# A change to a kernel

A Trainium2 kernel in Tile for eight cores. Each change is traced through the code before it is run; then its result is given, and at the end why.

## The inputs

From the reference program:

~~~python
D_MODEL = 1024
BATCH = 1
SEQ = 256
DEPTH = 2
CTX_LEN = 256
GRID_W = 64
ATTN_WIDTH = D_MODEL // 2
RWKV_WIDTH = D_MODEL - ATTN_WIDTH
ATTN_QK_DIM = 64
ATTN_V_DIM = 2 * ATTN_QK_DIM
ATTN_HEADS = ATTN_WIDTH // ATTN_V_DIM
ROPE_THETA = 10000.0
Q_BLOCK = 128
SUBLN_EPS = 1e-5
RWKV_HEAD = 64
RWKV_HEADS = RWKV_WIDTH // RWKV_HEAD
DECAY_LORA = 32
AAA_LORA = 32
MV_LORA = 32
GATE_LORA = 96
LNX_EPS = 64e-5
IN_SIZES = (ATTN_WIDTH, ATTN_WIDTH, ATTN_WIDTH,
            RWKV_WIDTH, RWKV_WIDTH, RWKV_WIDTH,
            2 * DECAY_LORA, 2 * AAA_LORA, GATE_LORA)
N_IN = sum(IN_SIZES)
D_FF = 2816
N_EXPERTS = 8
TOP_K = 2
D_FF_EXPERT = 3584
NORM_EPS = 1e-6
kernel_name = "hybrid_diffattn_rwkv7_moe_dit"
~~~

The reference program's inputs, by name, type and shape, before any split over the cores:

~~~text
x: bfloat16 [1, 256, 1024]
c: bfloat16 [1, 1024]
ctx: bfloat16 [1, 256, 1024]
c_ctx: bfloat16 [1024]
ada_w: bfloat16 [2, 1024, 6144]
ada_b: bfloat16 [2, 6144]
norm1_g: bfloat16 [2, 1024]
norm2_g: bfloat16 [2, 1024]
w_in: bfloat16 [2, 1024, 3296]
w_out: bfloat16 [2, 1024, 1024]
diff_lambda: bfloat16 [2, 4, 64]
subln_g: bfloat16 [2, 128]
rwkv_mu: bfloat16 [2, 3, 2, 512]
rwkv_w0: bfloat16 [2, 2, 512]
rwkv_w2: bfloat16 [2, 2, 32, 512]
rwkv_a0: bfloat16 [2, 2, 512]
rwkv_a2: bfloat16 [2, 2, 32, 512]
rwkv_v0: bfloat16 [1, 512]
rwkv_v1: bfloat16 [1, 512, 32]
rwkv_v2: bfloat16 [1, 32, 512]
rwkv_g2: bfloat16 [2, 96, 512]
rwkv_k_k: bfloat16 [2, 512]
rwkv_k_a: bfloat16 [2, 512]
rwkv_r_k: bfloat16 [2, 512]
lnx_w: bfloat16 [2, 512]
lnx_b: bfloat16 [2, 512]
ffn_w1: bfloat16 [1, 1024, 2816]
ffn_w3: bfloat16 [1, 1024, 2816]
ffn_w2: bfloat16 [1, 2816, 1024]
router_w: bfloat16 [1, 1024, 8]
exp_w1: bfloat16 [1, 8, 1024, 3584]
exp_w3: bfloat16 [1, 8, 1024, 3584]
exp_w2: bfloat16 [1, 8, 3584, 1024]
final_g: bfloat16 [1024]
~~~

## The kernel

This version passes the check below. Parts that the changes do not touch are left out, as marked.

~~~python
import contextlib
import math
import ml_dtypes
import numpy as np
import concourse.bass as bass
from concourse import mybir
BF = mybir.dt.bfloat16
HF = mybir.dt.float16
F32 = mybir.dt.float32
F32R = mybir.dt.float32r
I32 = mybir.dt.int32
A = mybir.AluOpType
F = mybir.ActivationFunctionType
AX = mybir.AxisListType
CAPS = (*range(88, 177, 8), 192, 208, 256)
GROUPS = [list(range(8))]
KAPPA = -math.exp(-0.5)
HEADS8 = ("core_a", "core_b", "hbm")
def input_shard_spec():
    s = HEADS8
    return {
        "rwkv_w0": (None, None, s),
# ... lines 23 to 40 left out
def _tables():
    p = np.arange(128)
    P, Q = np.meshgrid(p, p, indexing="ij")
# ... lines 44 to 72 left out
    row, col = (t // 64).astype(np.float32), (t % 64).astype(np.float32)
# ... lines 74 to 76 left out
    f32t = np.concatenate([np.tile(cos, (2, 1)), np.tile(sin, (2, 1))], axis=1)
    return bft.astype(ml_dtypes.bfloat16), f32t.astype(np.float32), ident.astype(ml_dtypes.bfloat16)
def kernel(tc, ins, outs):
    with tc.block(schedule_with_timeline_sim=True):
        Kernel(tc, ins, outs).run()
class Kernel:
    def __init__(self, tc, ins, outs):
        self.tc, self.nc, self.ins, self.out = tc, tc.nc, ins, outs[0]
        self.n = 0
        self.stack = contextlib.ExitStack()
        self.tanhs, self.lnset, self.lnlast = [], None, None
    def T(self, pool, shape, dt, tag, bufs=None):
        self.n += 1
        key = (getattr(pool, "name", id(pool)), tag)
        kw = {} if bufs is None else {"bufs": bufs}
        return pool.tile(list(shape), dt, name=f"{tag}_{self.n}", tag=tag, **kw)
    def PS(self, tag, shape=(128, 512), dt=F32, bufs=None):
        bufs = {"n0": 3, "n1": 3, "g": 4}.get(tag, bufs)
        return self.T(self.psum, shape, dt, tag, bufs)
    def exchange(self, pairs, **kw):
        tc = self.tc
        with tc.collective(replica_groups=GROUPS, shared_outs=[o for o, _ in pairs], sems=len(pairs)) as cc:
            incs = [cc.remote_dma_broadcast_einops(o, i, remote_sem=s, **kw) for s, (o, i) in zip(cc.sems, pairs)]
            for s, inc, (o, _) in zip(cc.sems, incs, pairs):
                cc.wait_inc(s, inc, acquire=[o])
    def gather(self, *pairs):
        self.exchange(pairs, repeat="R p f -> S p R f")
    def a2a(self, *pairs):
        self.exchange(pairs, rearrange="R P S F -> S P R F")
    def warm(self, n, after, tag="pj"):
        ps = self.PS(tag)
        for j in range(n):
            i = self.nc.tensor.matmul(ps[:], lhsT=self.onesb[:], rhs=self.mfull, start=j == 0, stop=j == n - 1)
            if j == 0:
                self.nosync(i, *after)
    def nosync(self, later, *earlier):
        for e in earlier:
            if e is not None:
                self.after(later, e, sync=False)
    def logexp(self):
        i = self.nc.scalar.preload_act_table_set("natural_log_exp_and_others")
        self.nosync(i, *self.tanhs)
        self.tanhs = []
        self.lnset = i
    def tanh(self, out, in_, **kw):
        i = self.nc.scalar.activation(out=out, in_=in_, func=F.Tanh, **kw)
        self.tanhs.append(i)
        if self.lnlast is not None:
            self.nosync(i, self.lnlast)
        return i
    def rsqrt(self, out, in_, scale, eps):
        bias = 0.0 if eps is None else self.eps[eps][: out.shape[0], :]
        i = self.nc.scalar.activation(out=out, in_=in_, func=F.Ln, scale=scale, bias=bias)
        self.nosync(i, self.lnset)
        self.lnlast = self.nc.scalar.activation(out=out, in_=out, func=F.Exp, scale=-0.5)
    def run(self):
        tc = self.tc
        with tc.sbuf_pool(name="per", bufs=1) as per:
            self.per = per
            pscm = tc.psum_pool(name="ps", bufs=2)
            self.psum = pscm.__enter__()
            with tc.sbuf_pool(name="ffn", bufs=1) as self.ffnp:
                with tc.sbuf_pool(name="l0", bufs=1) as self.wp:
                    adap = tc.sbuf_pool(name="adap", bufs=1, side="right")
                    self.adap = adap.__enter__()
                    with tc.sbuf_pool(name="emb", bufs=1) as self.emb:
                        self.setup()
                    def between():
                        self.own_tokens()
                        yield
                        yield from self.setup2()
                        adap.__exit__(None, None, None)
                        self.wl1 = self.enter(tc.sbuf_pool(name="wl1", bufs=1, side="right"))
                        self.layer1_tiles()
                    with tc.sbuf_pool(name="o0", bufs=1) as op:
                        with tc.sbuf_pool(name="m0", bufs=1) as pool:
                            self.mixer(0, pool, op, between)
                        self.mixer_out(0, op)
                self.ewp = self.enter(tc.sbuf_pool(name="ewp", bufs=1, side="right"))
                self.layer0()
            with tc.sbuf_pool(name="o1", bufs=1) as op:
                with tc.sbuf_pool(name="m1", bufs=1, reuse_waits="tile") as pool:
                    H1 = self.norm_gather(pool, 1, 0, 64, "h1")
                    self.h = lambda k, s: H1[k // 4][:, :, k % 4, 32 * s : 32 * s + 32]
                    self.hall = lambda k: H1[k // 4][:, :, k % 4, :].rearrange("p r (s t) -> p s r t", s=2)
                    self.mixer(1, pool, op)
                with tc.sbuf_pool(name="moe", bufs=1, reuse_waits="tile") as self.mp:
                    self.moe_buffers()
                    self.mixer_out(1, op)
                    H3 = self.norm_gather(self.mp, 1, 1, 32, "h3")
                    pscm.__exit__(None, None, None)
                    with tc.psum_pool(name="mps", bufs=1, reuse_waits="tile") as self.psum:
                        self.moe(H3)
                    with tc.psum_pool(name="fps", bufs=1, reuse_waits="tile") as self.psum:
                        self.combine()
            self.stack.close()
    def enter(self, cm):
        return self.stack.enter_context(cm)
    def load(self, out, in_, after=None):
        i = self.nc.sync.dma_start(out=out, in_=in_)
        if after is not None:
            self.after(i, after)
        return i
    def after(self, later, earlier, sync=True):
        cls = mybir.DependencyClass.Sync if sync else mybir.DependencyClass.NoSync
        info = mybir.DependencyInfo(cls, mybir.DependencyReason.DATA)
        self.tc.add_manual_dep(later.ins, earlier.ins.name, info, reason="paced load")
    def setup(self):
        nc, ins, per, wp = self.nc, self.ins, self.per, self.wp
        T = self.T
# ... lines 187 to 226 left out
        id2 = T(per, [128, 64], F32, "id2")
# ... lines 228 to 241 left out
        self.onesr, self.onesb, self.idf, self.idh, self.id2 = onesr, onesb, idf[:], idh, id2[:]
# ... lines 243 to 259 left out
        M = T(per, [128, 2, 6, 8, 2], F32, "M")
        self.M = M
# ... lines 262 to 318 left out
        nc.scalar.copy(out=ph[0:64, :], in_=pb[:, 0:19])
        nc.scalar.copy(out=ph[64:128, :], in_=pb[:, 0:19])
# ... lines 321 to 340 left out
    def diags(self, l, pool):
        nc, T, der, ph = self.nc, self.T, self.der, self.ph
        for j in (1, 2, 0):
            t = T(pool, [128, 3, 128], HF, f"mixd{l}{j}")
            c = 6 * l + 2 * j
            for i, co in enumerate((der[:, 3 * l + j : 3 * l + j + 1], ph[:, c : c + 1], ph[:, c + 1 : c + 2])):
                x = (nc.gpsimd if l else nc.vector).tensor_scalar(out=t[:, i, :], in0=self.idh[:], scalar1=co, scalar2=None, op0=A.mult)
                if l:
                    self.nosync(x, self.bhlast)
            self.mixd[l, j] = t
    def setup2(self):
        nc, ins, per, wp, T = self.nc, self.ins, self.per, self.wp, self.T
        v = nc.vector
        sc, ada, wvr, v1, ab, pc, M = self.sc, self.ada, self.wvr, self.v1, self.put_ab, self.pc, self.M
        dl = T(self.adap, [128, 2, 2, 2, 64], BF, "dl")
        li = [0.8 - 0.6 * math.exp(-0.3 * l) for l in range(2)]
        nc.gpsimd.dma_start(out=dl[:].rearrange("p l a b n -> p (l a b n)"), in_=ins["diff_lambda"].rearrange("l a n -> (l a n)").unsqueeze(0).to_broadcast([128, 512]))
        dm = T(self.adap, [128, 2, 2, 64], F32, "dm")
        nc.gpsimd.tensor_tensor(out=dm[:].rearrange("p l a n -> p (l a) n"), in0=dl[:, :, :, 0, :].rearrange("p l a n -> p (l a) n"), in1=dl[:, :, :, 1, :].rearrange("p l a n -> p (l a) n"), op=A.mult)
        ls = T(self.adap, [128, 4], F32, "ls")
        red = v.tensor_reduce(out=ls[:], in_=dm[:].rearrange("p l a n -> p (l a) n"), axis=AX.X, op=A.add)
        self.after(red, self.hlast, sync=False)
        nc.scalar.activation(out=ls[:], in_=ls[:], func=F.Exp)
        nlam = T(per, [128, 2], F32, "nlam")
# ... lines 365 to 384 left out
        for j, co in enumerate((c0v[:], mv[:, 0, :], mv[:, 1, :])):
            nc.gpsimd.tensor_tensor(out=dv[:, :, 32 * j : 32 * j + 32], in0=v1[:], in1=co.unsqueeze(2).to_broadcast([128, 4, 32]), op=A.mult)
        wvt = T(self.adap, [128, 4, 128], BF, "wvt")
        tp = self.PS("pj", (128, 512), BF)
        for q in range(4):
            nc.tensor.transpose(tp[:, q * 128 : q * 128 + 128], wvr[:, q * 128 : q * 128 + 128], self.idb)
        nc.scalar.copy(out=wvt[:].rearrange("p q n -> p (q n)"), in_=tp[:])
        ep = self.PS("pj")
        for q in range(4):
            nc.tensor.matmul(ep[:, 0:96], lhsT=wvt[:, q, :], rhs=dv[:, q, :], start=q == 0, stop=q == 3)
        nc.scalar.copy(out=pay2[:, 20:68].bitcast(HF), in_=ep[:, 0:96])
        yield
        self.gather((rc2[:], pay2[:]))
        for j in range(4):
            v.tensor_tensor(
                out=M[:, 0, 2:6].rearrange("p t k s -> p (t k) s").rearrange("p (r j) s -> p r j s", j=4)[:, :, j, :],
                in0=rc2[:, :, 2 * j : 2 * j + 2],
                in1=ab[:, 16:48].rearrange("p (r j) -> p r j", j=4)[:, :, j].unsqueeze(2).to_broadcast([128, 8, 2]),
                op=A.add,
            )
        for j in range(6):
            v.tensor_tensor(
                out=M[:, 1].rearrange("p t k s -> p (t k) s").rearrange("p (r j) s -> p r j s", j=6)[:, :, j, :],
                in0=rc2[:, :, 8 + 2 * j : 10 + 2 * j],
                in1=ab[:, 48:96].rearrange("p (r j) -> p r j", j=6)[:, :, j].unsqueeze(2).to_broadcast([128, 8, 2]),
                op=A.add,
            )
        em = T(self.per, [128, 8, 96], HF, "em")
        nc.gpsimd.tensor_copy(out=em[:], in_=rc2[:, :, 20:68].bitcast(HF))
        self.em = em
        self.coef(0, 1)
        self.coef(1, 0)
        self.coef(1, 1)
    def layer1_tiles(self):
        self.win.append(self.T(self.wl1, [128, 8, 800], BF, "win1"))
        self.wo.append(self.T(self.wl1, [128, 8, 1024], BF, "wo1"))
    def load_layer1(self, gate):
        self.load_win(self.wl1, 1, gate, gate, self.win[1])[1]()
    def load_wout1(self, gate):
        self.load(self.wo[1][:], self.ins["w_out"][1].rearrange("(k p) n -> p k n", p=128), gate)
    def expert_prefetch(self):
        self.ew = [self.ins[f"exp_w{i}"][0, 0] for i in (1, 3, 2)]
        self.wt = [self.T(self.ewp, [128, 4096], BF, f"ew{j}") for j in range(8)]
    def chunk_loads(self, lo, hi, gate):
        for j in range(lo, hi):
            self.chunk_load(j, j, gate)
    def moe_buffers(self):
        self.wt += [self.T(self.mp, [128, 4096], BF, f"ew{j}") for j in range(8, 12)]
    def chunk(self, j, slot):
        w = self.wt[slot][:]
        return w.rearrange("p (k n) -> p k n", k=4 if j % 3 == 2 else 8)
    def chunk_load(self, j, slot, gate=None, k=slice(None)):
        f, w = divmod(j, 3)
        src = self.ew[w]
        src = src[f * 512 : f * 512 + 512, :] if w == 2 else src[:, f * 512 : f * 512 + 512]
        self.load(self.chunk(j, slot)[:, k, :], src.rearrange("(k p) n -> p k n", p=128)[:, k, :], gate)
    def coef(self, l, which):
        nc = self.nc
        M, g = self.M, (self.g1, self.g2)[which]
        a = self.T(self.per, [128, 8, 2], F32, f"coef{l}{which}")
        nc.vector.tensor_scalar(out=a[:], in0=M[:, l, 3 * which + 1], scalar1=1.0, scalar2=None, op0=A.add)
        i = nc.vector.tensor_tensor(out=a[:], in0=a[:], in1=g[:, 8 * l : 8 * l + 8].unsqueeze(2).to_broadcast([128, 8, 2]), op=A.mult)
        self.AB[l, which] = (a, M[:, l, 3 * which])
        return i
    def modmm(self, sc, ada, t0, nt, dst):
        nc = self.nc
        ps = self.PS("pj")
        for j in range(nt):
            for k in range(8):
                nc.tensor.matmul(ps[:, 4 * j : 4 * j + 4], lhsT=ada[:, k, (t0 + j) * 128 : (t0 + j + 1) * 128], rhs=sc[:, k, :], start=k == 0, stop=k == 7)
        st = self.T(self.per, [128, 12, 4], F32, "mst", 2)
        nc.vector.tensor_copy(out=st[:, 0:nt, :].rearrange("p t c -> p (t c)"), in_=ps[:, 0 : 4 * nt])
        return nc.vector.tensor_tensor(out=dst.rearrange("p (t s) -> p t s", s=2), in0=st[:, 0:nt, 0:2], in1=st[:, 0:nt, 2:4], op=A.add)
    def load_win(self, pool, l, a1=None, a2=None, w=None):
        W = self.ins["w_in"][l].rearrange("(k p) n -> p k n", p=128)
        pid, half = self.pid, self.half
        w = w or self.T(pool, [128, 8, 800], BF, f"win{l}")
        G = W[:, :, 0:3072].rearrange("p k (g n) -> p k g n", n=512)
        self.load(w[:, :, 448:672], W[:, :, 3072:3296], a1)
# ... lines 464 to 466 left out
        def rest():
            self.nc.gpsimd.tensor_copy(out=w[:, :, 320:384], in_=w[:, :, 256:320])
            self.nc.gpsimd.tensor_copy(out=w[:, :, 192:256], in_=w[:, :, 128:192])
        return w, rest
    def load_head_small(self, l):
        nc, ins, per, T = self.nc, self.ins, self.per, self.T
        g = nc.gpsimd.dma_start
        if l == 0:
            self.lora, self.gw, self.lnx = [], [], []
        t = T(per, [128, 256], BF, f"lora{l}")
        nc.gpsimd.memset(t[:], 0.0)
        for d in range(2):
            g(out=t[32 * d : 32 * d + 32, 64 * d : 64 * d + 64], in_=ins["rwkv_w2"][l, d])
            g(out=t[64 + 32 * d : 96 + 32 * d, 128 + 64 * d : 192 + 64 * d], in_=ins["rwkv_a2"][l, d])
        self.lora.append(t)
        t = T(per, [96, 64], BF, f"gw{l}")
        g(out=t[:], in_=ins["rwkv_g2"][l])
        self.gw.append(t)
        t = T(per, [128, 2, 64], BF, f"lnx{l}")
        g(out=t[:, 0, :], in_=ins["lnx_w"][l].unsqueeze(0).to_broadcast([128, 64]))
        g(out=t[:, 1, :], in_=ins["lnx_b"][l].unsqueeze(0).to_broadcast([128, 64]))
        self.lnx.append(t)
        if l == 0:
            self.BD = T(per, [128, 8, 128], HF, "BDb")
            nc.gpsimd.memset(self.BD[:], 0.0)
            self.vfirst = T(per, [128, 256], F32, "vfirst")
            return
        v2 = T(per, [96, 64], BF, "v2")
        for j in range(3):
            g(out=v2[32 * j : 32 * j + 32, :], in_=ins["rwkv_v2"][0])
        self.v2 = v2
    def embed(self, xall):
        nc, wp, T = self.nc, self.wp, self.T
        ss = T(self.emb, [128, 4], F32, "ss")
        for i in range(4):
            junk = T(self.emb, [128, 1024], BF, "junk", 2)
            if i % 2:
# ... lines 504 to 525 left out
        for k in range(8):
            for s in range(2):
# ... lines 528 to 531 left out
                else:
                    x = nc.vector.tensor_scalar(out=o, in0=i, scalar1=a_, scalar2=b_, op0=A.mult, op1=A.add)
                    first = first or x
                    self.hlast = x
        self.h = lambda k, s: hT[:, k, s, :]
        self.hall = lambda k: hT[:, k].rearrange("p s t -> p (s t)")
        return first
    def own_tokens(self):
        nc, T, pid = self.nc, self.T, self.pid
        xown = self.xown
        X = T(self.per, [128, 8, 64], F32, "X")
        tp = self.PS("pj", (128, 8, 64), BF)
        for k in range(8):
            nc.tensor.transpose(tp[:, k, :], xown[:, k * 128 : k * 128 + 128], self.idb[0:64, 0:64])
        nc.scalar.copy(out=X[:], in_=tp[:])
        self.X = X
    def proj(self, l, c0, m, lo=0, halves=False, tag="pj"):
        nc = self.nc
        ps = self.PS(tag)
# ... lines 551 to 560 left out
    def proj2(self, l, c0):
        ps = self.PS("pj")
        w = self.win[l]
        for k in range(8):
            self.nc.tensor.matmul(ps[:], lhsT=w[:, k, c0 : c0 + 128], rhs=self.hall(k), start=k == 0, stop=k == 7)
            if k == 3:
                yield
        return ps
    def attn_proj(self, l, st):
        nc, wk, T = self.nc, self.sk, self.T
        v = nc.vector
        ps = yield from self.proj2(l, 0)
        if l == 0:
            nc.scalar.copy(out=st["qT"][:, 0:256], in_=ps[0:64, 0:256])
        nc.scalar.copy(out=st["kT"][:, 0:256], in_=ps[64:128, 0:256])
        qk = T(wk, [128, 256], HF, "qk")
        nc.scalar.copy(out=qk[:], in_=ps[:, 256:512])
# ... lines 578 to 584 left out
        nc.gpsimd.tensor_tensor(out=st["kT"][:, 256:512], in0=t1[64:128], in1=t2[64:128], op=A.add)
# ... lines 586 to 588 left out
        nc.scalar.copy(out=vT[:], in_=vp[:])
# ... lines 590 to 593 left out
        nc.scalar.copy(out=st["V"][:], in_=tp[:])
        yield
    def attn(self, l, st, s, snd):
        nc, wk, T = self.nc, self.sk, self.T
        v = nc.vector
# ... lines 599 to 622 left out
                nc.tensor.matmul(op[:, 0:128], lhsT=st["V"][:, j, :], rhs=pt[:, j * 128 : j * 128 + 128], start=j == 0, stop=j == nk - 1)
            nc.scalar.copy(out=snd[:, 4 * i : 4 * i + 4, off : off + 32], in_=op[:, 0:128].rearrange("p (r t) -> p r t", t=32))
            yield
    def mix(self, pool, ps, l, j, lo=0, hi=512, tag="pj"):
        nc = self.nc
        x = self.T(pool, [128, 512], HF, "mx")
        nc.scalar.copy(out=x[:, lo:hi], in_=ps[:, lo:hi])
        o = self.PS(tag)
        d = self.mixd[l, j]
        nc.tensor.matmul(o[:, lo:hi], lhsT=d[:, 0, :], rhs=x[:, lo:hi], start=True, stop=False)
        for c in range(lo, hi, 256):
            nc.tensor.matmul(o[:, c + 1 : c + 256], lhsT=d[:, 1, :], rhs=x[:, c : c + 255], start=False, stop=False)
            nc.tensor.matmul(o[:, c : c + 255], lhsT=d[:, 2, :], rhs=x[:, c + 1 : c + 256], start=False, stop=c + 256 >= hi)
        return o
    def sigmoid(self, out, in_, bias=0.0):
        act = self.nc.scalar.activation
        i = act(out=out, in_=in_, func=F.Exp, scale=-1.0, bias=bias)
        self.nosync(i, self.lnset)
        act(out=out, in_=out, func=F.Ln, bias=1.0)
        self.lnlast = act(out=out, in_=out, func=F.Exp, scale=-1.0)
    def rwkv_prep(self, l, R):
        nc, wk, T = self.nc, self.wk, self.T
        v, ph, der = nc.vector, self.ph, self.der
        g = nc.gpsimd
        def W(tag, dt=F32, rows=128, n=512):
            return T(wk if tag in keep else self.pk, [rows, n], dt, tag, 1)
        keep = {"bT", "kT_", "bh", "kh", "ah", "kd", "At", "Rr", "e2"}
        mm = nc.tensor.matmul
        pw, pa = self.PS("n0"), self.PS("n1")
        mm(pw[:], lhsT=self.onesb[0:1, :], rhs=self.w0[0:1, l, :].unsqueeze(1).to_broadcast([1, 4, 128]), start=True, stop=False)
        psl = self.proj(l, 448, 128)
        if l:
# ... lines 655 to 659 left out
        for i in range(4):
            mm(pw[:, 128 * i : 128 * i + 128], lhsT=lo[0:64, 128 * i : 128 * i + 128], rhs=self.lora[l][0:64, 0:128], start=False, stop=i == 3)
        mm(pa[:], lhsT=self.lora[l][64:128, 128:256], rhs=lo[64:128, :], start=True, stop=True)
        psk = self.proj(l, 256, 128)
# ... lines 664 to 684 left out
        self.warm(12, [], "n1")
        e1, e2, e3 = W("e1"), W("e2"), W("e3")
        i = nc.scalar.activation(out=e3[:], in_=E[:], func=F.Exp, scale=-KAPPA)
        self.nosync(i, self.lnset)
        ae = W("ae")
        g.tensor_scalar(out=ae[:], in0=tha[:], scalar1=0.5, scalar2=0.5, op0=A.mult, op1=A.add)
        g.tensor_tensor(out=ae[:], in0=ae[:], in1=e3[:], op=A.mult)
        kd = W("kd")
        v.tensor_tensor(out=kd[:], in0=k2[:], in1=fa[:], op=A.mult)
        sB = W("sB")
        self.rsqrt(sB[:], sp[:], 0.5, None)
        nc.scalar.activation(out=e1[:], in_=Ex[:], func=F.Exp, scale=KAPPA)
        self.lnlast = nc.scalar.activation(out=e2[:], in_=E[:], func=F.Exp, scale=KAPPA)
        PC = T(wk, [128, 8], F32, "PC")
        e2v = e2[:].rearrange("p (c t) -> p c t", t=64)
        g.tensor_copy(out=PC[0:64, :], in_=e2v[0:64, :, 63])
        g.tensor_copy(out=PC[64:128, :], in_=e2v[64:128, :, 0])
        pcb = PC[:].unsqueeze(2).to_broadcast([128, 8, 64])
        dPC = T(wk, [128, 8, 64], F32, "dPC")
        kk = sB
        c64 = lambda x: x.rearrange("p (c t) -> p c t", t=64)
        bT, kT = W("bT", F32R), W("kT_", F32R)
        bh, kh, ah = W("bh", HF), W("kh", HF), W("ah", HF)
        v.tensor_tensor(out=kT[:], in0=kd[:], in1=e3[:], op=A.mult)
        v.scalar_tensor_tensor(out=kk[:], in0=sB[:], scalar=1e12, in1=kw[:], op0=A.min, op1=A.mult)
        At, Rr = W("At", F32R), W("Rr", F32R)
        v.scalar_tensor_tensor(out=At[:], in0=kk[:], scalar=-1.0, in1=e1[:], op0=A.mult, op1=A.mult)
        v.tensor_tensor(out=bT[:], in0=kk[:], in1=ae[:], op=A.mult)
        nc.scalar.copy(out=ah[:], in_=At[:])
        g.tensor_tensor(out=c64(kh[:]), in0=c64(kT[:]), in1=pcb, op=A.mult)
        self.bhlast = g.tensor_tensor(out=c64(bh[:]), in0=c64(bT[:]), in1=pcb, op=A.mult)
        R.update(At=At, Rr=Rr, bT=bT, kT=kT, ah=ah, bh=bh, kh=kh, dPC=dPC, pcb=pcb, kd=kd, e2=e2)
        R["QT"] = T(wk, [128, 4, 128], HF, "QT")
        R["H"] = T(wk, [128, 8, 64], F32, "Hst")
        R["S"] = T(wk, [128, 9, 64], HF, "Sst")
        R["Sc"] = T(wk, [128, 8, 64], HF, "Sct")
        for nm, sh in (("rr", [128, 512]), ("gs", [96, 512]), ("Vt", [128, 2, 2, 2, 64])):
            R[nm] = T(wk, sh, HF, nm)
    def rwkv_prep2(self, l, R):
        nc, wk, T, sk = self.nc, self.wk, self.T, self.sk
        v, g, ph, der = nc.vector, nc.gpsimd, self.ph, self.der
        mm = nc.tensor.matmul
        lo_ = 256 * l
        raw = lambda: T(sk, [128, 4, 128], F32, "raw", 2)[:].rearrange("p a t -> p (a t)")
        psv = self.proj(l, 384, 64, halves=True)
        v2 = self.mix(sk, psv, l, 2, 0, 256)
# ... lines 731 to 734 left out
        else:
# ... lines 736 to 743 left out
            nc.scalar.copy(out=m3[32:64, :, 1:256], in_=p3[32:64, :, 0:255])
            nc.scalar.copy(out=m3[64:96, :, 0:255], in_=p3[64:96, :, 1:256])
            vg = self.PS("pj")
            for s in range(2):
                mm(vg[64 * s : 64 * s + 64, 0:256], lhsT=self.v2[:], rhs=vm[:, 256 * s : 256 * s + 256], start=True, stop=True)
            x = raw()
            sv, dvv = x[:, 0:256], x[:, 256:512]
            self.sigmoid(sv, vg[:, 0:256], der[:, 14:15])
            g.tensor_tensor(out=dvv, in0=self.vfirst[:], in1=vf[:], op=A.subtract)
            g.tensor_tensor(out=dvv, in0=sv, in1=dvv, op=A.mult)
            g.tensor_tensor(out=vb[:], in0=dvv, in1=vf[:], op=A.add)
        dPC = R["dPC"]
        g.tensor_tensor(out=dPC[:], in0=self.id2.unsqueeze(1).to_broadcast([128, 8, 64]), in1=R["pcb"], op=A.mult)
        VC = R["Vt"]
        tp = self.PS("pj")
        for i in range(2):
            mm(tp[:, i * 256 : i * 256 + 256], lhsT=vb[:, i * 128 : i * 128 + 128], rhs=self.cen, start=True, stop=True)
        nc.scalar.copy(out=VC[:].rearrange("p i c s k -> p (i c s k)"), in_=tp[:])
        R["V"] = VC[:, :, 1]
        R["V0"] = VC[:, :, 0]
        yield
        r2 = self.mix(sk, self.proj(l, 128, 128, lo_), l, 0, lo_)
        r = T(sk, [128, 512], HF, "r")
        nc.scalar.copy(out=r[:, lo_:], in_=r2[:, lo_:])
        v.tensor_tensor(out=R["Rr"][:, lo_:], in0=r2[:, lo_:], in1=R["e2"][:, lo_:], op=A.mult)
        g.tensor_tensor(out=R["rr"][:, lo_:], in0=r[:, lo_:], in1=R["kd"][:, lo_:], op=A.mult)
        for _ in range(8):
            yield
# ... lines 772 to 776 left out
    def rwkv_seg(self, l, s, need_y, R):
        nc, wk, T = self.nc, self.sk, self.T
        v = nc.vector
        mm = nc.tensor.matmul
        AA = (R["At"], R["Rr"])
        tok = lambda i: slice(256 * s + 128 * i, 256 * s + 128 * i + 128)
        tag = f"n{s}"
        NB = lambda: self.PS(tag)
        na = 2 if need_y else 1
        hs = [slice(0, 64), slice(64, 128)]
        def inter(lhs, rhs, n):
            out = []
            for d in range(2):
                b = NB()
                for i in range(2):
                    mm(b[:, 256 * i : 256 * i + n], lhsT=lhs(hs[d], i), rhs=rhs(hs[d], i), start=True, stop=True)
                out.append(b[:].rearrange("p (i a t) -> p i a t", i=2, a=2))
            return out
        DT = T(wk, [128, 2, 2, 128], HF, "DT", 2)
# ... lines 796 to 798 left out
        ri = T(wk, [128, 2, 2, 2, 128], HF, "ri", 2 - l) if need_y else None
        two = lambda m, n=2: m.unsqueeze(1).to_broadcast([128, n, 128])
        d2 = lambda m: m.rearrange("p (d t) -> p d t", d=2)
        mf = self.mfull.rearrange("p (d a t) -> p d a t", d=2, a=2)
        key = (R["bT"], R["kT"])
        def cross(a):
            out = []
            for d in range(2):
                b = NB()
                for j in range(2):
                    for i in range(2):
                        mm(b[:, 256 * j + 128 * i : 256 * j + 128 * i + 128], lhsT=key[j][hs[d], tok(i)], rhs=AA[a][hs[d], tok(i)], start=True, stop=True)
                out.append(b[:].rearrange("p (j i t) -> p j i t", j=2, i=2))
            return out
        b1 = cross(0)
        for d in range(2):
            v.tensor_tensor(out=DT[:, d], in0=b1[d][:, 0], in1=two(d2(self.m16t)[:, d]), op=A.mult)
        Y = T(wk, [128, 4, 128], HF, "Y1", 3)
        nc.gpsimd.tensor_tensor(out=Y[:], in0=DT[:].rearrange("p d i t -> p (d i) t"), in1=two(self.idh[:], 4), op=A.add)
        yield
        raw = T(wk, [128, 4, 128], F32, "raw", 2)
        b3 = inter(lambda h, i: AA[0][h, tok(i)], lambda h, i: R["bT"][h, tok(i)], 128)
        for d in range(2):
            v.tensor_tensor(out=Dm[:, d], in0=b3[d][:, :, 0, :], in1=two(d2(self.m16)[:, d]), op=A.mult)
# ... lines 823 to 827 left out
        def level(lev, Y, Pc, Pt):
# ... lines 829 to 831 left out
            NP = T(wk, [128, 4, 128], HF, "NP", 3)
            nc.scalar.copy(out=cat(NP), in_=ps[:])
            NT = None
            if lev < 2:
# ... lines 836 to 838 left out
                NT = T(wk, [128, 4, 128], HF, "NT", 3)
# ... lines 840 to 843 left out
            Z = T(wk, [128, 4, 128], HF, "Y1", 3)
# ... lines 845 to 850 left out
        tp = self.PS(tag, (128, 2, 384), HF)
        for j, nm in enumerate(("ah", "bh", "kh")):
            for i in range(2):
                nc.tensor.transpose(tp[:, i, 128 * j : 128 * j + 128], R[nm][:, tok(i)], self.idh)
        Rt = T(wk, [128, 2, 2, 2, 64], HF, "Rt", 2)
        BK = T(wk, [128, 2, 2, 128], HF, "BK", 2)
        nc.scalar.copy(out=Rt[:, :, :, 0, :].rearrange("p d i k -> p i d k"), in_=tp[:, :, 0:128].rearrange("p i (d k) -> p i d k", d=2))
        nc.scalar.copy(out=BK[:].rearrange("p i b k -> p i (b k)"), in_=tp[:, :, 128:384])
        yield
        Y, Pc, Pt = level(1, Y, Pc, Pt)
        yield
        av = NB()
        for d in range(2):
            for i in range(2):
                j = 2 * d + i
                mm(av[:, j * 64 : j * 64 + 64], lhsT=ak[:, d, i, :], rhs=R["V"][:, i, s, :], start=True, stop=True)
        nc.scalar.copy(out=Rt[:, :, :, 1, :], in_=av[:, 0:256].rearrange("p (d i k) -> p d i k", d=2, i=2))
# ... lines 868 to 870 left out
        yield
        ps = NB()
        Rj = Rt[:].rearrange("p d i a k -> p (d i) (a k)")
        Lj = fl(Lm)
        for j in range(4):
            mm(ps[:, j * 128 : j * 128 + 128], lhsT=Lj[:, j, :], rhs=Y[:, j, :], start=True, stop=True)
        M = T(wk, [128, 4, 128], HF, "Mm", 2)
        nc.scalar.copy(out=cat(M), in_=ps[:])
        ps = NB()
        for j in range(4):
            mm(ps[:, j * 128 : j * 128 + 128], lhsT=Y[:, j, :], rhs=Rj[:, j, :], start=True, stop=True)
        R1 = T(wk, [128, 4, 128], HF, "NP", 3)
        v.tensor_copy(out=cat(R1), in_=ps[:])
        def step(x, add):
            ps = NB()
            if add is not None:
                mm(ps[:], lhsT=self.idh[:], rhs=cat(add), start=True, stop=False)
            for j in range(4):
                mm(ps[:, j * 128 : j * 128 + 128], lhsT=M[:, j, :], rhs=x[:, j, :], start=add is None, stop=add is None or j == 3)
            return ps
        yield
# ... lines 892 to 896 left out
        v.tensor_tensor(out=cat(R2), in0=step(R1, None)[:], in1=cat(R1), op=A.add)
        yield
        Z = T(wk, [128, 4, 128], HF, "NT", 3)
        nc.scalar.copy(out=cat(Z), in_=step(R2, None)[:])
        yield
        ps = step(Z, R2)
        WU = T(wk, [128, 2, 2, 2, 64], HF, "WU", 2)
        pw = ps[:].rearrange("p (d i a k) -> p d i a k", d=2, i=2, a=2)
        nc.scalar.copy(out=WU[:, 0].rearrange("p i d k -> p d i k"), in_=pw[:, :, :, 0, :])
        v.tensor_copy(out=WU[:, 1].rearrange("p i d k -> p d i k"), in_=pw[:, :, :, 1, :])
        dk = lambda x: x.rearrange("p d k -> p (d k)")
        yield
        gh = []
        for c in range(2):
            h = hs[c]
            ps = NB()
            for i in range(2):
                o = 128 * i
                mm(ps[:, o : o + 128], lhsT=dk(WU[h, 0, i]), rhs=BK[h, i, 0, :], start=True, stop=True)
                o += 256
                mm(ps[:, o : o + 128], lhsT=BK[h, i, 0, :], rhs=dk(WU[h, 1, i]), start=True, stop=False)
                mm(ps[:, o : o + 128], lhsT=BK[h, i, 1, :], rhs=R["V"][h, i, s, :].unsqueeze(1).to_broadcast([64, 2, 64]), start=False, stop=True)
            gh.append(ps[:].rearrange("p (g i d k) -> p g i d k", g=2, i=2, d=2))
        base = 4 * s
        dp = R["dPC"][:, base : base + 4, :].rearrange("p (i c) k -> p c i k", c=2)
        for d in range(2):
            h = hs[d]
            bd = self.BD[h, base : base + 4, 64 * d : 64 * d + 64].rearrange("p (i c) k -> p c i k", c=2)
            hh = R["H"][h, base : base + 4, :].rearrange("p (i c) k -> p c i k", c=2)
            if d:
                bd, hh = bd[:, ::-1, ::-1, :], hh[:, ::-1, ::-1, :]
            for c in range(2):
                v.tensor_tensor(out=bd[:, c], in0=gh[c][h, 0, :, d, :], in1=dp[h, c], op=A.add)
                nc.scalar.copy(out=hh[:, c], in_=gh[c][h, 1, :, d, :])
        yield
        if need_y:
            qp = NB()
            for i in range(2):
                for d in range(2):
                    mm(qp[64 * d : 64 * d + 64, 128 * i : 128 * i + 128], lhsT=WU[:, 0, i, d, :], rhs=ri[:, d, 0, i, :], start=True, stop=True)
            v.tensor_tensor(out=R["QT"][:, 2 * s : 2 * s + 2, :], in0=qp[:, 0:256].rearrange("p (i t) -> p i t", i=2), in1=R["Rr"][:, 256 * s : 256 * s + 256].rearrange("p (i t) -> p i t", i=2), op=A.add)
        R["seg", s] = (WU, ri)
    def rwkv_chain(self, s, last, R):
        nc = self.nc
        S, H, Sc = R["S"], R["H"], R["Sc"]
        for st in range(4 * s, 4 * s + 4 - last):
            if st == 0:
                nc.vector.tensor_copy(out=S[:, 1, :], in_=H[:, 0, :])
                continue
            ps = self.PS(f"n{s}")
            nc.tensor.matmul(ps[:, 0:64], lhsT=self.BD[:, st, :], rhs=S[:, st, :], start=True, stop=True)
            yield
            nc.vector.tensor_tensor(out=S[:, st + 1, :], in0=ps[:, 0:64], in1=H[:, st, :], op=A.add)
        b = slice(4 * s, 4 * s + 4)
        nc.scalar.copy(out=Sc[0:64, b, :], in_=S[0:64, b, :])
        nc.vector.tensor_copy(out=Sc[64:128, b, :], in_=S[64:128, b, :][:, ::-1, :])
    def rwkv_out(self, l, R, snd):
        nc, wk, T = self.nc, self.sk, self.T
        v, g = nc.vector, nc.gpsimd
        mm = nc.tensor.matmul
        segs = range(l, 2)
        n = 2 * len(segs)
        yp = self.PS("n0")
        gp = self.PS("n1")
        V = R["V"]
        for s in segs:
            WU, ri = R["seg", s]
            for i in range(2):
                q = 2 * (s - l) + i
                o = yp[:, q * 64 : q * 64 + 64]
                tk = slice(256 * s + 128 * i, 256 * s + 128 * i + 128)
                mm(gp[:, q * 64 : q * 64 + 64], lhsT=R["gs"][:, tk], rhs=self.gw[l][:], start=True, stop=True)
                mm(gp[:, 256 + q : 257 + q], lhsT=R["rr"][:, tk], rhs=self.rkb[:, l : l + 1], start=True, stop=True)
                for c in range(2):
                    mm(yp[64 * c : 64 * c + 64, q * 64 : q * 64 + 64], lhsT=R["QT"][:, 2 * s + i, 64 * c : 64 * c + 64], rhs=R["Sc"][:, 4 * s + 2 * i + c, :], start=True, stop=False)
                for d in range(2):
                    mm(o, lhsT=ri[:, d, 1, i, :], rhs=V[:, i, s, :], start=False, stop=False)
                    mm(o, lhsT=ri[:, d, 0, i, :], rhs=WU[:, 1, i, d, :], start=False, stop=d == 1)
        bc = lambda x: x.unsqueeze(2).to_broadcast([128, n, 64])
        ln = self.lnx[l]
        rk = T(wk, [128, n], F32, "rks")
        nc.scalar.copy(out=rk[:], in_=gp[:, 256 : 256 + n])
        ga = T(wk, [128, n, 64], F32, "yga")
        nc.scalar.copy(out=ga[:].rearrange("p q k -> p (q k)"), in_=gp[:, 0 : 64 * n])
        pre = T(wk, [128, n, 64], F32, "ypre")
        for s in segs:
            q = slice(2 * (s - l), 2 * (s - l) + 2)
            g.tensor_tensor(out=pre[:, q, :], in0=R["V0"][:, :, s, :], in1=rk[:, q].unsqueeze(2).to_broadcast([128, 2, 64]), op=A.mult)
        g.tensor_tensor(out=pre[:], in0=pre[:], in1=ln[:, 1, :].unsqueeze(1).to_broadcast([128, n, 64]), op=A.add)
        g.tensor_tensor(out=pre[:], in0=pre[:], in1=ga[:], op=A.mult)
        g.tensor_tensor(out=ga[:], in0=ga[:], in1=ln[:, 0, :].unsqueeze(1).to_broadcast([128, n, 64]), op=A.mult)
        y3 = yp[:, 0 : 64 * n].rearrange("p (q k) -> p q k", k=64)
        sq = T(wk, [128, n, 64], BF, "ysq")
# ... lines 990 to 1003 left out
        nc.scalar.copy(out=snd[:], in_=tp[:].rearrange("p (r t) -> p r t", t=32))
    def mixer(self, l, pool, op, between=None):
        nc, T, tc = self.nc, self.T, self.tc
        self.wk = pool
        na = 64 if l == 0 else 32
        sa, ra = T(op, [128, 8, na], HF, "sa"), T(op, [128, 8, na], HF, "ra")
        self.sr = T(op, [128, 8, 32], HF, "sr")
        st = dict(qT=T(pool, [64, 512], HF, "qT"), kT=T(pool, [64, 512], HF, "kT"), V=T(pool, [128, 4, 128], HF, "Vat"))
        R = {}
        with tc.sbuf_pool(name=f"pk{l}", bufs=1, reuse_waits="tile") as self.pk:
            self.rwkv_prep(l, R)
        def attn_all():
            yield from self.attn_proj(l, st)
            for s in range(l, 2):
                yield from self.attn(l, st, s, sa)
            self.a2a((ra[:], sa[:]))
            yield from self.wout_attn(l, op, ra, na)
        def seg(s):
            yield from self.rwkv_seg(l, s, s >= l, R)
            if s == 0:
                yield from self.rwkv_chain(0, 0, R)
        with tc.sbuf_pool(name=f"sk{l}", bufs=1, reuse_waits="tile") as self.sk:
            gens = [(0, seg(0)), (0, seg(1)), (0, self.rwkv_prep2(l, R)), (2, attn_all())]
            if between is not None:
                gens.append((6, between()))
            n = 0
            while gens:
                for x in list(gens):
                    if x[0] <= n and next(x[1], gens) is gens:
                        gens.remove(x)
                n += 1
            for _ in self.rwkv_chain(1, 1, R):
                pass
            self.rwkv_out(l, R, self.sr)
    def mixer_out(self, l, op):
        na = 64 if l == 0 else 32
        rr = self.T(op, [128, 8, 32], HF, "rrc")
        self.a2a((rr[:], self.sr[:]))
        self.wout_rwkv(l, op, rr, na)
    def wout_attn(self, l, pool, ra, na):
        nc, T = self.nc, self.T
# ... lines 1045 to 1051 left out
        st = self.PS("pj")
# ... lines 1053 to 1058 left out
        ps = self.PS("pj")
# ... lines 1060 to 1066 left out
        nc, T = self.nc, self.T
        rv = rr[:].rearrange("p (a m) f -> p a m f", m=2)
        ob = T(pool, [128, 4, na], HF, "obr")
        eng = [nc.scalar.copy, nc.vector.tensor_copy, nc.gpsimd.tensor_copy, nc.scalar.copy]
# ... lines 1071 to 1084 left out
    def seg_bc(self, t, na, hf):
        t = t[:, 4 * hf : 4 * hf + 4, :]
        if na == 64:
            return t.unsqueeze(3).to_broadcast([128, 4, 2, 32])
        return t[:, :, 1:2].to_broadcast([128, 4, 32])
    def xview(self, t, na):
        if na == 64:
            return t.rearrange("p k (s t) -> p k s t", s=2)
        return t
    def xhalf(self, na, hf):
        return self.X[:, 4 * hf : 4 * hf + 4, 64 - na : 64]
    def resid(self, pool, l, typ, ps, na, hf):
        nc = self.nc
        t = self.T(pool, [128, 4, na], F32, "rsd", 2)
        X = self.xhalf(na, hf)
        psv = ps.rearrange("p (k t) -> p k t", k=4)
        nc.vector.tensor_tensor(out=self.xview(t[:], na), in0=self.xview(psv, na), in1=self.seg_bc(self.M[:, l, typ], na, hf), op=A.mult)
        nc.vector.tensor_tensor(out=X, in0=X, in1=t[:], op=A.add)
    def norm(self, pool, na, a, b, outs):
        nc, T = self.nc, self.T
        ps = self.PS("n0")
        xs = []
        for hf in range(2):
            X = self.xhalf(na, hf)
# ... lines 1109 to 1117 left out
        for hf in range(2):
            x = xs[hf]
            nc.vector.tensor_tensor(out=x[:] if b is not None else outs[hf], in0=x[:], in1=rb[:].unsqueeze(1).to_broadcast([128, 4, na]), op=A.mult)
            if b is not None:
                nc.vector.tensor_tensor(out=self.xview(outs[hf], na), in0=self.xview(x[:], na), in1=b(hf), op=A.add)
    def norm_mod(self, pool, l, which, na, outs):
        a, b = self.AB[l, which]
        self.norm(pool, na, lambda hf: self.seg_bc(a[:], na, hf), lambda hf: self.seg_bc(b, na, hf), outs)
    def norm_gather(self, pool, l, which, na, tag):
        h = [self.T(pool, [128, 4, na], HF, f"{tag}s{i}") for i in range(2)]
        H = [self.T(pool, [128, 8, 4, na], HF, f"{tag}g{i}") for i in range(2)]
        self.norm_mod(pool, l, which, na, [x[:] for x in h])
        self.warm(12, [self.normmm], "n1")
        self.gather(*((H[i][:].rearrange("p r k t -> p r (k t)"), h[i][:].rearrange("p k t -> p (k t)")) for i in range(2)))
        return H
    def layer0(self):
        nc, tc, T = self.nc, self.tc, self.T
# ... lines 1135 to 1168 left out
    def moe(self, H):
        tc, nc, T, mp = self.tc, self.nc, self.T, self.mp
        v = nc.vector
        mm = nc.tensor.matmul
# ... lines 1173 to 1216 left out
        PM = T(mp, [128, 2, 256], HF, "PM")
# ... lines 1218 to 1220 left out
        hs = T(mp, [128, 8, 256], HF, "hs")
# ... lines 1222 to 1237 left out
        for i in tc.Switch(idx, len(CAPS), hint="tokens"):
            self.experts(CAPS[i], htm, PM, lg, mx, hs, gs, y)
    def pick(self, htm, PM, hs, o, n):
        per = max(d for d in (1, 2, 4, 8) if d * n <= 512)
        for j, k0 in enumerate(range(0, 8, per)):
            gp = self.PS("g", bufs=4)
            for k in range(per):
                for t in range(2):
                    self.nc.tensor.matmul(gp[:, k * n : k * n + n], lhsT=htm[:, t, (k0 + k) * 128 : (k0 + k + 1) * 128], rhs=PM[:, t, o : o + n], start=t == 0, stop=t == 1)
            (self.nc.scalar.copy if j % 2 else self.nc.vector.tensor_copy)(out=hs[:, k0 : k0 + per, o : o + n], in_=gp[:, 0 : per * n].rearrange("p (k t) -> p k t", k=per))
    def gates(self, lg, mx, PM):
        nc, T, mp = self.nc, self.T, self.mp
# ... lines 1250 to 1258 left out
        PW = T(mp, [128, 2, 256], HF, "PW")
# ... lines 1260 to 1263 left out
        nc, T, mp = self.nc, self.T, self.mp
        v = nc.vector
        ps = [self.PS("g", bufs=4) for _ in range(2)]
# ... lines 1267 to 1276 left out
    def reload(self, *js):
        for j in js:
            if j < 21:
                self.chunk_load(j, j - 12)
    def experts(self, n, htm, PM, lg, mx, hs, gs, y):
        nc, T, mp = self.nc, self.T, self.mp
        v = nc.vector
        mm = nc.tensor.matmul
        blocks = [(o, min(128, n - o)) for o in range(0, n, 128)]
        per = 4 if n <= 128 else 2
# ... lines 1287 to 1289 left out
        PT = []
        def weights():
            PW = self.gates(lg, mx, PM)
            for b, (o, m) in enumerate(blocks):
                tp = self.PS("g", (128, 256), HF, bufs=4)
                for t in range(2):
                    nc.tensor.transpose(tp[:m, t * 128 : t * 128 + 128], PW[:, t, o : o + m], self.idh)
                pt = T(mp, [128, 256], HF, f"PT{b}")
                nc.scalar.copy(out=pt[:m], in_=tp[:m])
                PT.append(pt)
# ... lines 1300 to 1372 left out
    def combine(self):
        self.lnset = None
        nc, T, tc, mp = self.nc, self.T, self.tc, self.mp
        mm = nc.tensor.matmul
# ... lines 1377 to 1393 left out
        OT = [self.wt[i][0:32, :].rearrange("p (r d) -> p r d", r=8) for i in range(2)]
# ... lines 1395 to 1398 left out
~~~

## The check

Each version is built for the chip and then run in the instruction-level simulator with its race detector on. The run must end, and the outputs must be finite and agree with the reference within bounds. A version can fail by a data race, a semaphore race, a deadlock, NaN or inf, wrong values, a read of memory that it has not written, or a refusal by the build. The simulator fills memory that was never written with NaN and refuses most reads of bytes that still belong to an earlier tile. Tile gives a tile its slot at its first write; tiles of one tag take their slots in the order in which the code first writes them, while other ready work may be reordered; a deadlock over slots is found when the kernel is built.

## Change 1, to the kernel above

~~~diff
--- before.py
+++ after.py
@@ -396,14 +396,14 @@
         yield
         self.gather((rc2[:], pay2[:]))
         for j in range(4):
-            v.tensor_tensor(
+            nc.gpsimd.tensor_tensor(
                 out=M[:, 0, 2:6].rearrange("p t k s -> p (t k) s").rearrange("p (r j) s -> p r j s", j=4)[:, :, j, :],
                 in0=rc2[:, :, 2 * j : 2 * j + 2],
                 in1=ab[:, 16:48].rearrange("p (r j) -> p r j", j=4)[:, :, j].unsqueeze(2).to_broadcast([128, 8, 2]),
                 op=A.add,
             )
         for j in range(6):
-            v.tensor_tensor(
+            nc.gpsimd.tensor_tensor(
                 out=M[:, 1].rearrange("p t k s -> p (t k) s").rearrange("p (r j) s -> p r j s", j=6)[:, :, j, :],
                 in0=rc2[:, :, 8 + 2 * j : 10 + 2 * j],
                 in1=ab[:, 48:96].rearrange("p (r j) -> p r j", j=6)[:, :, j].unsqueeze(2).to_broadcast([128, 8, 2]),
@@ -412,9 +412,8 @@
         em = T(self.per, [128, 8, 96], HF, "em")
         nc.gpsimd.tensor_copy(out=em[:], in_=rc2[:, :, 20:68].bitcast(HF))
         self.em = em
-        self.coef(0, 1)
-        self.coef(1, 0)
-        self.coef(1, 1)
+        for x in ((0, 1), (1, 0), (1, 1)):
+            self.coef(*x, nc.gpsimd)
     def layer1_tiles(self):
         self.win.append(self.T(self.wl1, [128, 8, 800], BF, "win1"))
         self.wo.append(self.T(self.wl1, [128, 8, 1024], BF, "wo1"))
@@ -438,12 +437,13 @@
         src = self.ew[w]
         src = src[f * 512 : f * 512 + 512, :] if w == 2 else src[:, f * 512 : f * 512 + 512]
         self.load(self.chunk(j, slot)[:, k, :], src.rearrange("(k p) n -> p k n", p=128)[:, k, :], gate)
-    def coef(self, l, which):
+    def coef(self, l, which, eng=None):
         nc = self.nc
         M, g = self.M, (self.g1, self.g2)[which]
         a = self.T(self.per, [128, 8, 2], F32, f"coef{l}{which}")
-        nc.vector.tensor_scalar(out=a[:], in0=M[:, l, 3 * which + 1], scalar1=1.0, scalar2=None, op0=A.add)
-        i = nc.vector.tensor_tensor(out=a[:], in0=a[:], in1=g[:, 8 * l : 8 * l + 8].unsqueeze(2).to_broadcast([128, 8, 2]), op=A.mult)
+        eng = eng or nc.vector
+        eng.tensor_scalar(out=a[:], in0=M[:, l, 3 * which + 1], scalar1=1.0, scalar2=None, op0=A.add)
+        i = eng.tensor_tensor(out=a[:], in0=a[:], in1=g[:, 8 * l : 8 * l + 8].unsqueeze(2).to_broadcast([128, 8, 2]), op=A.mult)
         self.AB[l, which] = (a, M[:, l, 3 * which])
         return i
     def modmm(self, sc, ada, t0, nt, dst):
@@ -487,8 +487,6 @@
         g(out=t[:, 1, :], in_=ins["lnx_b"][l].unsqueeze(0).to_broadcast([128, 64]))
         self.lnx.append(t)
         if l == 0:
-            self.BD = T(per, [128, 8, 128], HF, "BDb")
-            nc.gpsimd.memset(self.BD[:], 0.0)
             self.vfirst = T(per, [128, 256], F32, "vfirst")
             return
         v2 = T(per, [96, 64], BF, "v2")
@@ -713,8 +711,9 @@
         nc.scalar.copy(out=ah[:], in_=At[:])
         g.tensor_tensor(out=c64(kh[:]), in0=c64(kT[:]), in1=pcb, op=A.mult)
         self.bhlast = g.tensor_tensor(out=c64(bh[:]), in0=c64(bT[:]), in1=pcb, op=A.mult)
-        R.update(At=At, Rr=Rr, bT=bT, kT=kT, ah=ah, bh=bh, kh=kh, dPC=dPC, pcb=pcb, kd=kd, e2=e2)
+        R.update(At=At, Rr=Rr, bT=bT, kT=kT, ah=ah, bh=bh, kh=kh, dPC=dPC, PC=PC, kd=kd, e2=e2)
         R["QT"] = T(wk, [128, 4, 128], HF, "QT")
+        R["G"] = T(wk, [128, 8, 64], HF, "Gst")
         R["H"] = T(wk, [128, 8, 64], F32, "Hst")
         R["S"] = T(wk, [128, 9, 64], HF, "Sst")
         R["Sc"] = T(wk, [128, 8, 64], HF, "Sct")
@@ -753,7 +752,14 @@
             g.tensor_tensor(out=dvv, in0=sv, in1=dvv, op=A.mult)
             g.tensor_tensor(out=vb[:], in0=dvv, in1=vf[:], op=A.add)
         dPC = R["dPC"]
-        g.tensor_tensor(out=dPC[:], in0=self.id2.unsqueeze(1).to_broadcast([128, 8, 64]), in1=R["pcb"], op=A.mult)
+        PC = R["PC"][:].rearrange("p (s q) -> p s q", q=4)
+        for h, rev in ((slice(0, 64), 1), (slice(64, 128), -1)):
+            g.tensor_tensor(
+                out=dPC[h].rearrange("p (s q) k -> p s q k", q=4),
+                in0=self.id2[h].unsqueeze(1).unsqueeze(1).to_broadcast([64, 2, 4, 64]),
+                in1=PC[h, :, ::rev].unsqueeze(3).to_broadcast([64, 2, 4, 64]),
+                op=A.mult,
+            )
         VC = R["Vt"]
         tp = self.PS("pj")
         for i in range(2):
@@ -906,28 +912,21 @@
         v.tensor_copy(out=WU[:, 1].rearrange("p i d k -> p d i k"), in_=pw[:, :, :, 1, :])
         dk = lambda x: x.rearrange("p d k -> p (d k)")
         yield
-        gh = []
-        for c in range(2):
-            h = hs[c]
-            ps = NB()
-            for i in range(2):
-                o = 128 * i
-                mm(ps[:, o : o + 128], lhsT=dk(WU[h, 0, i]), rhs=BK[h, i, 0, :], start=True, stop=True)
-                o += 256
-                mm(ps[:, o : o + 128], lhsT=BK[h, i, 0, :], rhs=dk(WU[h, 1, i]), start=True, stop=False)
-                mm(ps[:, o : o + 128], lhsT=BK[h, i, 1, :], rhs=R["V"][h, i, s, :].unsqueeze(1).to_broadcast([64, 2, 64]), start=False, stop=True)
-            gh.append(ps[:].rearrange("p (g i d k) -> p g i d k", g=2, i=2, d=2))
-        base = 4 * s
-        dp = R["dPC"][:, base : base + 4, :].rearrange("p (i c) k -> p c i k", c=2)
+        ps = NB()
         for d in range(2):
-            h = hs[d]
-            bd = self.BD[h, base : base + 4, 64 * d : 64 * d + 64].rearrange("p (i c) k -> p c i k", c=2)
-            hh = R["H"][h, base : base + 4, :].rearrange("p (i c) k -> p c i k", c=2)
-            if d:
-                bd, hh = bd[:, ::-1, ::-1, :], hh[:, ::-1, ::-1, :]
+            h2 = hs[d]
             for c in range(2):
-                v.tensor_tensor(out=bd[:, c], in0=gh[c][h, 0, :, d, :], in1=dp[h, c], op=A.add)
-                nc.scalar.copy(out=hh[:, c], in_=gh[c][h, 1, :, d, :])
+                h = hs[c]
+                for i in range(2):
+                    o = 64 * (3 - 2 * i - c if d else 2 * i + c)
+                    mm(ps[h2, o : o + 64], lhsT=WU[h, 0, i, d, :], rhs=BK[h, i, 0, h2], start=True, stop=True)
+                    o += 256
+                    mm(ps[h2, o : o + 64], lhsT=BK[h, i, 0, h2], rhs=WU[h, 1, i, d, :], start=True, stop=False)
+                    mm(ps[h2, o : o + 64], lhsT=BK[h, i, 1, h2], rhs=R["V"][h, i, s, :], start=False, stop=True)
+        b4 = slice(4 * s, 4 * s + 4)
+        pg = ps[:].rearrange("p (g q k) -> p g q k", g=2, q=4)
+        v.tensor_tensor(out=R["G"][:, b4, :], in0=pg[:, 0], in1=R["dPC"][:, b4, :], op=A.add)
+        nc.scalar.copy(out=R["H"][:, b4, :], in_=pg[:, 1])
         yield
         if need_y:
             qp = NB()
@@ -944,7 +943,8 @@
                 nc.vector.tensor_copy(out=S[:, 1, :], in_=H[:, 0, :])
                 continue
             ps = self.PS(f"n{s}")
-            nc.tensor.matmul(ps[:, 0:64], lhsT=self.BD[:, st, :], rhs=S[:, st, :], start=True, stop=True)
+            for h in (slice(0, 64), slice(64, 128)):
+                nc.tensor.matmul(ps[h, 0:64], lhsT=R["G"][h, st, :], rhs=S[h, st, :], start=True, stop=True)
             yield
             nc.vector.tensor_tensor(out=S[:, st + 1, :], in0=ps[:, 0:64], in1=H[:, st, :], op=A.add)
         b = slice(4 * s, 4 * s + 4)
~~~

### Trace

1. The diff, hunk by hunk.
 - `setup2`: ten adds into `M` (4 for layer 0, 6 for layer 1) move from Vector to GpSimd, and three `coef` calls pass `nc.gpsimd`.
 - `coef`: takes `eng`, default `nc.vector`.
 - `load_head_small`: `BDb` [128, 8, 128] HF and its memset go.
 - `rwkv_prep`: `R` loses `pcb` and gains `PC`; a new tile `Gst` [128, 8, 64] HF.
 - `rwkv_prep2`: `dPC` is built in two partition halves, the second with chunks reversed inside each segment.
 - `rwkv_seg`: two banks `gh[0]`, `gh[1]` become one bank `ps`, 24 matmuls of 64x64 output, then one Vector add into `G` and one ScalarE copy into `H`.
 - `rwkv_chain`: one K=128 matmul on `BD` becomes two K=64 matmuls on the halves of `G`.

2. GpSimd adds. Operands are `M`, `rc2`, `ab`, `g1`/`g2` and `a`, all SBUF tiles with no PSUM among them. The shape per trip is [128, 8, 2], unchanged. `coef(*x, nc.gpsimd)` binds l, which, eng. Could a Q7 core read another core's partitions stale? Every operand uses the same partitions as its output, so no Q7 core reads what another Q7 core wrote, and Tile adds the waits. `rc2` arrives through `self.gather`, whose `cc.wait_inc(s, inc, acquire=[o])` precedes the reads, and `em` already read `rc2` on GpSimd. This closes.

3. Removal of `BD`. Its printed users are the memset, the `bd` writes and the chain matmul; all three are replaced. Off-diagonal zeros were needed only for the K=128 product. SBUF: `per` loses 8*128*2 = 2048 bytes, `m0`/`m1` gain 8*64*2 = 1024. No growth in total.

4. `pcb` leaves `R`. Its reader was `in1=R["pcb"]`, now gone; the local `pcb` still serves `kh` and `bh`. `PC` is written on both halves by `g.tensor_copy(out=PC[0:64, :]...)` and its sibling before any read. Operands of the new product: out [64, 2, 4, 64], `id2[h]` with two unsqueezes broadcast to the same, `PC[h, :, ::rev]` unsqueezed to [64, 2, 4, 1] and broadcast. Partition plus three free dims, all SBUF. Legal.

5. Is the order of chunks right? Old code for d=1 used `bd[:, ::-1, ::-1, :]`, so (i, c) landed at step 2(1-i)+(1-c) = 3-2i-c, with `dPC` chunk 2i+c added. New: `o = 64 * (3 - 2 * i - c)` for d=1, and `dPC` upper half at q holds `PC` chunk 3-q. Trips: d=1, i=0, c=0 goes to q=3, which holds chunk 0; i=1, c=1 goes to q=0, holding chunk 3. For d=0, q=2i+c with chunk q. The same sums.

6. Are the products the same? Old group 0 gave the full (d k)x(d' k') product, and only `gh[c][h, 0, :, d, :]` was read, the diagonal block. New: `WU[h, 0, i, d, :]` [64, 64] by `BK[h, i, 0, h2]` [64, 64], out at partitions `h2`. The second group swaps operands as before and accumulates with `V[h, i, s, :]`. Equal.

7. Written bits in the single bank. Each `start=True` clears bits over the bank on quadrants `h2`. The only two-matmul group is start then stop, issued adjacently on the same columns, with no other start between. Group 0 is complete in one matmul. In issue order no accumulation is lost. All 8 slots of 64 columns are written on both halves: 4 (i, c) pairs at 0..255 and 4 at 256..511, so the reads of `pg[:, 0]` and `pg[:, 1]` are covered.

8. Can two matmuls of this bank run together? For d=0, c=0 the operands start at partition 0 with K=64: row tile 0. For c=1 they start at partition 64: row tile 64. Both write `ps[h2, ...]`, partitions 0..63, so the same bank and quadrants 0 and 1. The sequence for d=0 is: six matmuls of c=0 (i=0 columns 0 and 256 twice, i=1 columns 128 and 384 twice), then c=1 beginning at column 64. The sixth and seventh matmuls are on disjoint row groups, so the array may overlap them. The same happens for d=1 on quadrants 2 and 3.

9. Does anything order them? In the old code each c had its own `ps = NB()`, so each row tile had its own bank; `inter` and `cross` likewise take `b = NB()` per d, the row half. The new `ps = NB()` stands before both loops. The Trainium skill's PSUM page says that different row tiles may not access one bank at once, that software must synchronise them, and that two such writes into one bank and quadrant raise the collision error, at 4 or more fp32 columns per matmul. Here each writes 64. Tile gives two TensorE instructions queue order only, which it states is not enough across row tiles. Disjoint columns do not help. No semaphore or other-engine step stands between the sixth and seventh matmuls. In-order completion does not close this: the TensorE page has matmuls of different row groups starting about 4 ns apart and streaming together. The finding stands: an unordered PSUM bank conflict, in both segments and both layers.

10. Chain matmuls. `G[0:64]` to `ps[0:64]` and `G[64:128]` to `ps[64:128]`: row tiles 0 and 64, one bank, different quadrants. The measured collision is per bank and quadrant, though the vendor's wording covers the bank. A weaker instance of the same hazard. Values: block diagonal equals two halves. `G` steps read are 1..3 and 4..6, and each is written by its segment's add over `b4`.

11. Slots and engines. One `NB` fewer per segment eases tags n0/n1. The Vector add and ScalarE copy both read the one bank; Tile serialises two engines on a bank. No cycle appears. The left-out lines of `rwkv_prep2`, `level` and `setup2` decide nothing here.

12. Forecast. The arithmetic, layouts and space hold. The one strong fault is step 9, met first in layer 0's `rwkv_seg`; step 10 comes later and is doubtful. The expected first failure is a PSUM conflict between row tiles, reported as a race. The remaining doubt is whether the detector models row tiles of one engine.

Verdict before the run: it fails with a data race (chance of passing: 27 in 100).

### Result

The version failed with a data race.

~~~text
concourse.bass_interp.WorkerRaceCondition: Worker process crashed during simulation: 1 (exit code 1), 2 (exit code 1), 3 (exit code 1), 4 (exit code 1), 5 (exit code 1), 6 (exit code 1), 7 (exit code 1), 8 (exit code 1)
Worker 1 raised bass_rust.PsumBankConflict: PSUM bank conflict (core 0): PE WRITE(n0_258_1123) and the earlier PE WRITE(n0_258_1123) both use PSUM bank 0, partitions 0-31, and nothing orders them: the earlier instruction is PE instruction #846 and engine PE is only synchronized with PE instructions through #812. PSUM collision: two Tensor Engine matmuls from different row tiles (stationary operands at SBUF partitions 0 and 64, tiling mode 64x64) write the same PSUM bank quadrant (partitions 0-63 and 0-63) without ordering. The PE array runs different row tiles of one tiling mode concurrently;  [cut]
Prior Instruction I-1129 :  PE Matmult out=[dt.float32@n0_258_1123_set+384:[[512, 64], [1, 64]]] in=[dt.float16@Vt_113_505_set+384:[[512, 64], [1, 64]], dt.float16@BK_160_686_set+384:[[512, 64], [1, 64]]] start_tensor_calc=False stop_tensor_calc=True tile_size=(64, 64) tile_position=(0, 0) ldweights=False  layer=timed_kernel
Current Instruction I-1130 :  PE Matmult out=[dt.float32@n0_258_1123_set+64:[[512, 64], [1, 64]]] in=[dt.float16@BK_160_686_set+32768:[[512, 64], [1, 64]], dt.float16@WU_248_1086_set+32768:[[512, 64], [1, 64]]] start_tensor_calc=True stop_tensor_calc=True tile_size=(64, 64) tile_position=(64, 0) ldweights=False  layer=timed_kernel
Prior Instruction Traceback:
File "kernel.py", line 81, in kernel
Kernel(tc, ins, outs).run()
File "kernel.py", line 153, in run
self.mixer(0, pool, op, between)
File "kernel.py", line 1032, in mixer
if x[0] <= n and next(x[1], gens) is gens:
~~~

## Trying a fix

Steps 8 and 9 found it: I-1129 (row tile 0, column 384) and I-1130 (row tile 64, column 64) are the sixth and seventh writes to bank n0_258_1123, partitions 0-63. Step 10's chain writes share no quadrant. Two banks, chosen by chunk parity, give each quadrant one row tile.

~~~diff
--- before.py
+++ after.py
@@ -913,19 +913,21 @@
         dk = lambda x: x.rearrange("p d k -> p (d k)")
         yield
-        ps = NB()
+        gh = [NB(), NB()]
         for d in range(2):
             h2 = hs[d]
-            for c in range(2):
-                h = hs[c]
+            for b in range(2):
+                h, ps = hs[b ^ d], gh[b]
                 for i in range(2):
-                    o = 64 * (3 - 2 * i - c if d else 2 * i + c)
+                    o = 64 * (i ^ d)
                     mm(ps[h2, o : o + 64], lhsT=WU[h, 0, i, d, :], rhs=BK[h, i, 0, h2], start=True, stop=True)
-                    o += 256
+                    o += 128
                     mm(ps[h2, o : o + 64], lhsT=BK[h, i, 0, h2], rhs=WU[h, 1, i, d, :], start=True, stop=False)
                     mm(ps[h2, o : o + 64], lhsT=BK[h, i, 1, h2], rhs=R["V"][h, i, s, :], start=False, stop=True)
         b4 = slice(4 * s, 4 * s + 4)
-        pg = ps[:].rearrange("p (g q k) -> p g q k", g=2, q=4)
-        v.tensor_tensor(out=R["G"][:, b4, :], in0=pg[:, 0], in1=R["dPC"][:, b4, :], op=A.add)
-        nc.scalar.copy(out=R["H"][:, b4, :], in_=pg[:, 1])
+        par = lambda x: x[:, b4, :].rearrange("p (i b) k -> p b i k", b=2)
+        for b in range(2):
+            pg = gh[b][:, 0:256].rearrange("p (g i k) -> p g i k", g=2, i=2)
+            v.tensor_tensor(out=par(R["G"])[:, b], in0=pg[:, 0], in1=par(R["dPC"])[:, b], op=A.add)
+            nc.scalar.copy(out=par(R["H"])[:, b], in_=pg[:, 1])
         yield
         if need_y:
~~~

Bank b takes row half b for d=0 and 1-b for d=1, so different row tiles meet in a bank only on different quadrants. Chunk 2(i^d)+b equals the old order, and 256 columns per bank are written. Two n-tag slots of three are held, as before the change. The risk is a bank-wide rule, which would also refuse the chain's two halves; the message speaks of bank quadrants, so a pass is likely. Chance of passing: 84 in 100.

The patched version passed the check.

The run confirms that one row tile per bank quadrant satisfies the check, with the chain's halves left alone; the patched version was not run on a chip. The patch cures the fault. It gives up the single bank and the single Vector add and ScalarE copy per segment: there are now two of each, as many banks as before the change. The chain's two matmuls, and the two banks of the patched `rwkv_seg`, still put two row tiles in one bank, on different quadrants.

## Why change 1 failed

The deciding rule is on the Trainium skill's PSUM page: TensorE writes from different row tiles of one tiling mode into one bank and quadrant need software to order them. Queue order does not, and disjoint columns do not help.

In the passing kernel, `ps = NB()` inside `for c` gave each row half its own bank.

On a chip, that page measures error 1004 at 4 or more fp32 columns, and the failing version's matmuls write 64, so that error is to be expected when the two overlap. The patched version still has two row tiles in one bank on different quadrants: the vendor's wording forbids row tiles in one bank, while the measured case is one bank and quadrant.

The trace in hindsight. The forecast was right, by the right cause: steps 8 and 9 decided it, and both hold. Step 12's doubt, whether the detector models row tiles of one engine, is settled: it does. Step 10's chain matmuls, two row tiles of one bank in different quadrants, remain in the patched version, so the check accepts them; the vendor's wording forbids that form when the two overlap, and no run on a chip shown here settles it. Step 2 leans on left-out lines, since the allocations of `rc2`, `ab`, `g1` and `g2` are not printed, but the patched version keeps those GpSimd adds.

To carry over. When a change merges PSUM tiles of matmuls that use only part of the array's rows (here K=64), list for each bank and 32-partition quadrant the start partitions of the stationary operands: two different row tiles of one tiling mode there, ordered by nothing but the queue, can collide even on disjoint columns.
